# A change to a kernel

A Trainium2 kernel in raw Bass. Each change is traced through the code before it is run; then its result is given, and at the end why.

## The inputs

From the reference program:

~~~python
D_MODEL = 1024
BATCH = 1
SEQ = 2048
DEPTH = 1
DEC_BATCH = 8
DEC_SEQ = 1
PAST_LEN = 512
PAGE_SIZE = 128
D_MIX = D_MODEL
C_CONV = D_MIX // 2
N_HEADS = 8
HEAD_DIM = (D_MIX - C_CONV) // N_HEADS
N_KV_HEADS = 2
GROUP = N_HEADS // N_KV_HEADS
CONV_W = 31
N_IDX_HEADS = 4
IDX_DIM = 64
TOPK_MAX = 256
N_META = 16
NUM_BUCKETS = 32
MAX_DISTANCE = 128
Q_BLOCK = 128
EPS = 1e-6
LN_EPS = 1e-5
PROJ_SIZES = (C_CONV, C_CONV, C_CONV,
              N_HEADS * HEAD_DIM, N_KV_HEADS * HEAD_DIM,
              N_KV_HEADS * HEAD_DIM, N_HEADS * HEAD_DIM,
              N_IDX_HEADS * IDX_DIM, IDX_DIM, N_IDX_HEADS)
PROJ_SPLITS = tuple(int(s) for s in np.cumsum(PROJ_SIZES)[:-1])
D_IN = int(sum(PROJ_SIZES))
kernel_name = "hymba_conformer_dsa_decode_step"
_drawn_inputs = setup_inputs
def setup_inputs(seed: int = 0) -> dict:
    key = jax.random.key(seed)
    ks = jax.random.split(key, 17)
    n_pages = PAST_LEN // PAGE_SIZE
    n_pool = (DEC_BATCH * n_pages * 5) // 4
    nrm = jax.random.normal
    page_table = jax.random.permutation(ks[6], n_pool)[:DEC_BATCH * n_pages].reshape(DEC_BATCH, n_pages).astype(jnp.int32)
    return {
        "x_prompt": nrm(ks[0], (BATCH, SEQ, D_MODEL), jnp.float32),
        "x_sample": nrm(ks[1], (DEC_BATCH, DEC_SEQ, D_MODEL), jnp.float32),
        "cache_k": nrm(ks[2], (DEPTH, n_pool, PAGE_SIZE, N_KV_HEADS, HEAD_DIM), jnp.float32),
        "cache_v": nrm(ks[3], (DEPTH, n_pool, PAGE_SIZE, N_KV_HEADS, HEAD_DIM), jnp.float32),
        "cache_idx_k": nrm(ks[4], (DEPTH, n_pool, PAGE_SIZE, IDX_DIM), jnp.float32),
        "state_conv": 0.5 * nrm(ks[5], (DEPTH, DEC_BATCH, CONV_W - 1, C_CONV), jnp.float32),
        "page_table": page_table,
        "meta_tokens": nrm(ks[7], (N_META, D_MODEL), jnp.float32),
        "rel_bias": 0.5 * nrm(ks[8], (NUM_BUCKETS, N_HEADS), jnp.float32),
        "norm_g": 1.0 + 0.05 * nrm(ks[9], (DEPTH, D_MODEL), jnp.float32),
        "w_in": nrm(ks[10], (DEPTH, D_MODEL, D_IN), jnp.float32) * D_MODEL ** -0.5,
        "conv_w": nrm(ks[11], (DEPTH, CONV_W, C_CONV), jnp.float32) * CONV_W ** -0.5,
        "conv_b": 0.02 * nrm(ks[12], (DEPTH, C_CONV), jnp.float32),
        "conv_ln_g": 1.0 + 0.05 * nrm(ks[13], (DEPTH, C_CONV), jnp.float32),
        "conv_ln_b": 0.02 * nrm(ks[14], (DEPTH, C_CONV), jnp.float32),
        "w_out": nrm(ks[15], (DEPTH, D_MIX, D_MODEL), jnp.float32) * D_MIX ** -0.5,
        "final_norm_g": 1.0 + 0.05 * nrm(ks[16], (D_MODEL,), jnp.float32),
    }
def setup_inputs(seed=0):
    import zlib
    import numpy as np
    out = dict(_drawn_inputs(seed))
    spreads = {}
    factors = {'rel_bias': 3.731, 'conv_b': 5.936, 'conv_ln_g': 3.434, 'conv_ln_b': 8.0}
    for name, (base, spread) in spreads.items():
        noise = np.random.default_rng([zlib.crc32(name.encode()), seed]).standard_normal(out[name].shape)
        drawn = base * np.exp(spread * noise) if base else spread * noise
        out[name] = __import__('jax').numpy.asarray(drawn.astype(out[name].dtype))
    for name, factor in factors.items():
        out[name] = (out[name] * factor).astype(out[name].dtype)
    return out
~~~

## The kernel

This version passes the check below. Parts that the changes do not touch are left out, as marked.

~~~python
import concourse.bass as bass
from concourse import mybir
from contextlib import ExitStack
import math
import numpy as np
f32 = mybir.dt.float32
f32r = mybir.dt.float32r
bf16 = mybir.dt.bfloat16
i32 = mybir.dt.int32
ALU = mybir.AluOpType
ACT = mybir.ActivationFunctionType
AX = mybir.AxisListType
D = 1024
KC = D // 128
SEQ, META = 2048, 16
LP = SEQ + META
P = 128
# ... lines 18 to 20 left out
SROW, NS = 32, 8
C = 512
# ... lines 23 to 123 left out
def project_norm_and_keys(nc, t, mem):
# ... lines 125 to 135 left out
    with ExitStack() as ctx:
        sb = lambda n, s, d=f32: ctx.enter_context(nc.sbuf_tensor(n, s, d))
        sem = lambda n: ctx.enter_context(nc.semaphore(n))
# ... lines 139 to 176 left out
        def _(sp):
# ... lines 178 to 185 left out
            def write_natural(i):
                sp.wait_ge(nat_done, i + 1)
                n = natst[:, i % 2]
                for p0, rows, what in ([(0, P, "p")] if i < LAST else [(0, LREM, "p"), (SROW, NS, "s")]):
                    r = slice(i * P, i * P + rows)
# ... lines 191 to 193 left out
                    q = slice(p0, p0 + rows)
# ... lines 195 to 393 left out
def project_and_select(nc, t, mem):
# ... lines 395 to 404 left out
    with ExitStack() as ctx:
        sb = lambda n, s, d=f32: ctx.enter_context(nc.sbuf_tensor(n, s, d))
        sem = lambda n: ctx.enter_context(nc.semaphore(n))
# ... lines 408 to 463 left out
        def made(eng, m):
# ... lines 465 to 490 left out
        def _(sp):
# ... lines 492 to 494 left out
            def store_staged(m):
# ... lines 496 to 507 left out
                made(sp, m)
                if kind in ("iq", "q"):
                    if kind == "iq" and hh == 1 and j == 0 and b == 0:
                        sp.wait_ge(pe_job, max(x for x in score_jobs if jobs[x][1] in GROUPS[1]) + 1)
                    for part_no, src in enumerate((hst, lst)):
                        for side in range(2):
                            rows = slice(64 * side, 64 * side + 64)
                            to = slice(64 * part_no, 64 * part_no + 64)
                            if kind == "iq":
                                sp.dma_start(iqs[to, 2 * j + side, cols].bitcast(f32),
                                             src[rows, s, 0:k * P].bitcast(f32)).then_inc(out_s[s], 16)
                            else:
                                head = j + 4 * side
                                sp.dma_start(t.d_q[tiles[0]:tiles[-1] + 1, to, head, :].rearrange("i p t -> p i t"),
                                             src[rows, s, 0:k * P].bitcast(f32).rearrange("p (i t) -> p i t", t=P))\
# ... lines 523 to 605 left out
        def _(act):
# ... lines 607 to 617 left out
            for n, job in enumerate(jobs):
# ... lines 619 to 632 left out
                if job[0] == "proj":
# ... lines 634 to 636 left out
                    if kind == "ub":
                        if j or h:
                            made(act, max(m for m, s in enumerate(staged_jobs) if s[0] < n and s[1] == "ua"))
# ... lines 640 to 643 left out
                    if m >= 2:
                        made(act, m - 2)
                        slot_free(act, m - 2)
                    if kind in ("iq", "q"):
                        if h == 0 and b == 0:
# ... lines 649 to 654 left out
                            else:
                                for side in range(2):
                                    rows = slice(64 * side, 64 * side + 64)
                                    nc.scalar.activation(qpad[rows, j + 4 * side::NS * NH + NH], cols[rows],
# ... lines 659 to 698 left out
        def _(pe):
# ... lines 700 to 705 left out
            for n, job in enumerate(jobs):
# ... lines 707 to 732 left out
                elif job[0] == "uT":
                    m = stage_of_u[job[1:]]
                    made(pe, m)
# ... lines 736 to 985 left out
def attend_and_convolve(nc, t, mem):
    pairs = [(LAST, GRP - 1)] + [(i, j) for i in TILE_ORDER[1:] for j in range(GRP)]
    sides = lambda p: 2 if p else 1
# ... lines 989 to 991 left out
    NP_ = len(pairs)
# ... lines 993 to 996 left out
    for p, (i, j) in enumerate(pairs):
        ujobs += [("L", p, side, a, k) for side in range(sides(p)) for a, k in bank_pieces(i)]
# ... lines 999 to 1001 left out
    def groups(p):
        n = nblk(pairs[p][0])
        g = -(-n // per(p))
        ends = [-(-n * e // g) for e in range(g + 1)]
        return [(b, e - b) for b, e in zip(ends, ends[1:])]
    u_pieces = lambda p: [(side, a, k) for side in range(sides(p)) for a, k in bank_pieces(pairs[p][0])]
    ptjobs = [("page", 0), ("page", 1), ("own", 0)] + [("page", b) for b in range(2, NS)] + [("sT", 0), ("sP", 0)]
    for p, (i, j) in enumerate(pairs):
        ptjobs += [("T", p, b, k) for b, k in groups(p)]
# ... lines 1011 to 1016 left out
    pt_no = {j: n for n, j in enumerate(ptjobs)}
    tjobs = [j for j in ptjobs if j[0] == "T"]
    t_no = {j: n for n, j in enumerate(tjobs)}
    pv_after = lambda p: NS + 1 + sum(len(groups(x)) for x in range(p + 1))
    tile_no = {i: n for n, i in enumerate(TILE_ORDER)}
    band0 = lambda i: max(0, (i - 1) * P)
    LW = LAST * P
    with ExitStack() as ctx:
        sb = lambda n, s, d=f32: ctx.enter_context(nc.sbuf_tensor(n, s, d))
        sem = lambda n: ctx.enter_context(nc.semaphore(n))
        kh, kl = mem.kh, mem.kl
        vs = sb("vs", [128, NT, 128])
        L = sb("L", [128, 4, LW])
        L0 = L[:, :, :].rearrange("p b c -> p (b c)")[:, 0:NT * P]
        Lrow = lambda b, a, e: L0[:, a:e] if b == 0 else L[:, b, a:e]
        yc = mem.big[:, 0:NW * P].rearrange("p (n c) -> p n c", c=P)
        early = yc[:, :, :].rearrange("p n c -> p (n c)")
        band = sb("band", [128, NH, 2 * P])
        bm = sb("bm", [128, 2, NH, 2 * P])
        q16 = sb("q16", [128, NKV, P], f32r)
        band16 = sb("band16", [128, P + LREM])
        mask = sb("mask", [128, 2, LP], bf16)
        qt = sb("qt", [128, 2, NH, P], f32r)
        gate = sb("gate", [128, 2, GRP, P])
        pts = sb("pts", [128, 2, 8 * P])
        key_part = lambda b: pts[:, b % 3 // 2, b % 3 % 2 * 4 * P:][:, 0:4 * P]
        rb = sb("rb", [128, 2, GRP, P])
        mix = sb("mix", [128, 2, GRP, P])
        es = sb("es", [128, 2, NH])
        ri = sb("ri", [128, 2, NH])
        rx = mem.big[:, NW * P:NW * P + GRP * 2 * HD].rearrange("p (g a d) -> p g a d", g=GRP, a=2)
        mx = sb("mx", [128, 4, 8])
        nm = sb("nm", [128, 4])
        bc = early[0:32, 0:LS]
        sS = early[0:NS * NH, LS:2 * LS]
        m16 = early[0:NS, 2 * LS:3 * LS]
        qp = early[:, 3 * LS:3 * LS + NS * NS * NH].rearrange("p (a b) -> p a b", a=NS)
        rel = sb("rel", [32, NH])
        relrep = sb("relrep", [32, NS, NH])
        own = early[0:NS, 3 * LS + NS * NS * NH:3 * LS + NS * NS * NH + 256]
        ownT = sb("ownT", [128, NS])
        flags_at = 3 * LS + NS * NS * NH + 256
        m16b = early[0:NS, flags_at:flags_at + LS // 2 + 1].bitcast(bf16)[:, 0:LS]
        smx, ssum = sb("smx", [NS * NH, 1]), sb("ssum", [NS * NH, 1])
        spick = sb("spick", [NS * NH, NS])
        sown = sb("sown", [NS, NS * NH])
        som = sb("som", [128, GRP, NS])
        uw = mem.uw[:, :].rearrange("p (n c) -> p n c", c=2 * QA)
        ht = sb("ht", [128, WIN, 2 * QA])
        flip = sb("flip", [128, 2, 128])
        cbt = sb("cbt", [128, P])
        spare = uw[:, :, :].rearrange("p a b -> p (a b)")
        cT = spare[:, 0:2 * C].rearrange("p (s g t) -> p s g t", s=2, t=P)
        y2 = spare[:, 2 * C:2 * C + (NS + 1) * P].rearrange("p (n c) -> p n c", c=P)
        s1, s2 = sb("s1", [128, 2, NS + 1]), sb("s2", [128, 2, NS + 1])
        mean, var, rs = sb("mean", [128, 2, NS + 1]), sb("var", [128, 2, NS + 1]), sb("rs", [128, 2, NS + 1])
        ve, mhalf = sb("ve", [128, NS + 1]), sb("mhalf2", [128, NS + 1])
        s1_done, sub_done, y2_done, s2_done, rs_done, turn_zero = [sem(x) for x in
            ("s1_done", "sub_done", "y2_done", "s2_done", "rs_done", "turn_zero")]
        ptab = mem.ptab
        U = ctx.enter_context(nc.psum_tensor("psU", [128, 2, 512], f32))
        PT = ctx.enter_context(nc.psum_tensor("psT", [128, 2, 8 * P], f32))
        OT = ctx.enter_context(nc.psum_tensor("psO", [128, 2, 512], f32))
        logits_bank = lambda n: U[:, n % 2]
        sample_logits = U[:, :, :].rearrange("p a b -> p (a b)")
        kpage = key_pages(mem)
        vpage = L[:, 2:4, :].rearrange("p a b -> p (a b)")[:, 0:NS * NPAGE * 128].rearrange("p (n d) -> p n d", d=128)
        c_in, band_in, v_in, s_in, pg_in = sem("c_in2"), sem("band_in"), sem("v_in"), sem("s_in"), mem.pg_in
        vp_in = sem("vp_in")
        q_in = [sem(f"q_in{s}") for s in range(2)]
# ... lines 1087 to 1093 stand in the diff
        vpp_in = sem("vpp_in")
        spick_done, som_done, pad_done = sem("spick_done"), sem("som_done"), sem("pad_done")
        q16_zero, mix_zero, b16_in = sem("q16_zero"), sem("mix_zero"), sem("b16_in")
        uw_in, ht_in, uw_zero, pstep, fc_in, conv_out = [sem(x) for x in
            ("uw_in", "ht_in", "uw_zero", "pstep", "fc_in", "conv_out")]
# ... lines 1099 to 1104 stand in the diff
                return at[:, NWP - 1:NW]
            return at[:, 0:WPT * LAST].rearrange("p (w i) c -> p w i c", i=LAST)[:, :, NORM[k][0]:NORM[k][1] + 1]
        def norm_flat(k, at):
            return at[:, 0:NS + 1] if NORM[k][0] == LAST else at[:, 0:2 * WPT].rearrange("p (w i) -> p w i", i=2)
        norm_count = lambda k: NS + 1 if NORM[k][0] == LAST else 2 * WPT
        turned = {i: n for n, i in enumerate(i for tiles in NORM for i in tiles)}
        block = ctx.enter_context(nc.Block())
        hp = NS * NPAGE // 2
        masks_loaded = lambda n: 16 * (n // 2 + (1 if n % 2 else NH))
        q_loaded = lambda n: 16 * (n // 2 + (1 if n % 2 else 2))
        def tile_of_step(p):
            return pairs[p][0] if 0 <= p < NP_ and pairs[p][1] == GRP - 1 else None
        @block.sync
        def _(sp):
            sp.dma_start(qp[:, :, :].rearrange("p a b -> p (a b)"), t.d_qs).then_inc(s_in, 16)
            sp.dma_start(own[:, 0:128], t.nk_s[0, :, 0].rearrange("b n d -> b (n d)")).then_inc(s_in, 16)
            sp.dma_start(own[:, 128:256], t.nv_s[0, :, 0].rearrange("b n d -> b (n d)")).then_inc(s_in, 16)
            sp.dma_start(m16b[:, :], t.d_mask[LAST, SROW:SROW + NS, 0:LS]).then_inc(s_in, 16)
            sp.dma_start(bc[:, :], t.consts[0:32, NCONST + BANDX:NCONST + BANDX + LS]).then_inc(c_in, 16)
            sp.dma_start(rel[:, :], t.rel_bias).then_inc(c_in, 16)
            def load_tile(n):
                i = TILE_ORDER[n]
                s = n % 2
                if n >= 2:
                    sp.wait_ge(tile_done, n - 1)
                if n == 0:
                    sp.wait_ge(q16_zero, 1)
                    for side in range(NKV):
                        at = slice(64 * side, 64 * side + 64)
                        sp.dma_start(q16[:, side, at].rearrange("p (h t) -> p h t", t=LREM).bitcast(f32),
                                     t.d_q[i, :, GRP * side:GRP * side + GRP, 0:LREM]).then_inc(q_in[s], 16)
                    for h in range(NH):
                        sp.dma_start(mask[h * LREM:(h + 1) * LREM, s, 0:LP], t.d_mask[i, 0:LREM, 0:LP]).then_inc(m_in[s], 16)
                else:
                    sp.dma_start(qt[:, s].bitcast(f32), t.d_q[i]).then_inc(q_in[s], 16)
                sp.dma_start(gate[:, s], t.d_ga[:, :, i * P:(i + 1) * P].rearrange("c p t -> p c t")).then_inc(g_in[s], 16)
                if n and i >= 2:
                    sp.dma_start(mask[:, s, 0:width(i)], t.d_mask[i, :, 0:width(i)]).then_inc(m_in[s], 16)
            def load_windows(q):
                if q:
                    sp.wait_ge(pe_pt, last_conv(q - 1))
                else:
                    sp.wait_ge(uw_zero, 1)
                    sp.wait_ge(pe_pt, pt_no["page", NS - 1] + 1)
                main = WPT * LAST
                for r in range(2):
                    b = 2 * q + r
                    a0, a1, a2 = CB * r, CB * r + WIN, CB * r + WROWS
                    u = t.d_un[b].rearrange("p s c -> p (s c)")
                    sp.dma_start(ht[a0:a2, :, :].rearrange("p m c -> p (m c)"),
                                 bass.AP(t.d_cw.tensor, b * HROWS * CB, [[CB, WROWS], [1, WIN * CB]])).then_inc(ht_in, 16)
                    sp.dma_start(uw[a1:a2, 0:main, :].rearrange("p (w i) c -> p w (i c)", w=WPT),
                                 u[:, CB:(LAST + 1) * CB].rearrange("(w p) x -> p w x", p=WIN)).then_inc(uw_in, 16)
                    sp.dma_start(uw[a1:a2, main, :], u[0:WIN, NT * CB:USLOT * CB]).then_inc(uw_in, 16)
                    sp.dma_start(uw[a0:a1, LAST:main, :].rearrange("p (w i) c -> p w (i c)", w=WPT - 1),
                                 u[0:P - WIN, CB:(LAST + 1) * CB].rearrange("(w p) x -> p w x", p=WIN)).then_inc(uw_in, 16)
                    sp.dma_start(uw[a0:a1, 0:LAST, :].rearrange("p i c -> p (i c)"), u[P - WIN:P, 0:LAST * CB]).then_inc(uw_in, 16)
                    sp.dma_start(uw[a0:a1, main, :], u[P - WIN:P, LAST * CB:NT * CB]).then_inc(uw_in, 16)
                    sp.dma_start(uw[a0 + 2:a1, NWP:NW, :],
                                 t.state_conv[0, :, :, CB * b:CB * b + CB].rearrange("b k c -> k b c")).then_inc(uw_in, 16)
                    sp.dma_start(uw[a1:a1 + 1, NWP:NW, :], t.d_un[b:b + 1, SROW:SROW + NS, NT, :]).then_inc(uw_in, 16)
            load_tile(0)
            for h in range(NH):
                sp.dma_start(band16[h * LREM:(h + 1) * LREM, :],
                             bass.AP(t.d_r.tensor, P - 1 + h * BANDX, [[NH * BANDX - 1, LREM], [1, P + LREM]])).then_inc(b16_in, 16)
            sp.dma_start(band[:, :, :], bass.AP(t.d_r.tensor, P - 1, [[NH * BANDX - 1, P], [BANDX, NH], [1, 2 * P]])).then_inc(band_in, 16)
            sp.dma_start(vs[:, 0:LAST, :], t.nv_p[0, 0, 0:LAST * P].rearrange("(i p) n d -> p i (n d)", p=P)).then_inc(v_in, 16)
            sp.dma_start(vs[0:LREM, LAST, :], t.nv_p[0, 0, LAST * P:LP].rearrange("p n d -> p (n d)")).then_inc(v_in, 16)
            load_known_pages(sp, range(hp, 2 * hp), mem.numbers, t.cache_v, vpage, vp_in)
# ... lines 1174 to 1198 left out
            for p in range(NP_ + 3):
# ... lines 1200 to 1202 left out
                for k, tiles in enumerate(NORM):
                    if p == TURN_STEP[k] + 1:
                        for i in tiles:
                            n = turned[i]
                            sp.wait_ge(act_pt, act_copies(("Y", k, i)))
                            sp.dma_start(t.d_y[:, :, i * P:(i + 1) * P].rearrange("g c t -> c g t"), cT[:, n % 2]).then_inc(cT_out[n % 2], 16)
                x = p - TURN_STEP[-1] - 2
                if x == 0:
                    sp.wait_ge(pe_pt, pt_no["Y", len(NORM) - 1, NORM[-1][-1]] + 1)
# ... lines 1212 to 1225 left out
        def _(pool):
# ... lines 1227 to 1251 left out
                    pool.wait_ge(b16_in, 16 * NH)
                    G.tensor_tensor(out=bm[:, s, 0, 0:k], in0=band16[:, :], in1=mask[:, s, a:a + k], op=ALU.add).then_inc(bm_ready, 1)
                    return
                G.tensor_tensor(out=bm[:, s, :, 0:k], in0=band[:, :, j0:j0 + k],
                                in1=mask[:, s, a:a + k].unsqueeze(1).to_broadcast([128, NH, k]), op=ALU.add).then_inc(bm_ready, 1)
            def squares(k):
                n = norm_count(k)
                pool.wait_ge(sub_done, k + 1)
                if k == 0:
                    G.memset(cT[:, 0], 0.0).then_inc(turn_zero, 1)
                else:
                    pool.wait_ge(s2_done, k)
                if NORM[k][0] == LAST:
                    to = y2[:, 0:n, :]
                else:
                    to = y2[:, 0:n, :].rearrange("p (w i) c -> p w i c", i=2)
                G.tensor_tensor(out=to, in0=norm_windows(k, yc), in1=norm_windows(k, yc), op=ALU.mult).then_inc(y2_done, 1)
            def inverse_deviation(k):
                n = norm_count(k)
                pool.wait_ge(act_pt, act_copies(("V", k)))
                chained(G.tensor_scalar(ve[:, 0:n], var[:, k % 2, 0:n], 1.0, LN_EPS, ALU.mult, ALU.add))
                G.tensor_tensor(out=rs[:, k % 2, 0:n], in0=ve[:, 0:n], in1=mhalf[:, 0:n], op=ALU.pow).then_inc(rs_done, 1)
            chained(G.memset(mhalf[:, :], -0.5))
            mask_step = [0, 0] + [first_step(n - 1) + 1 for n in range(2, NT)]
            for p in range(NP_):
                for k in range(len(NORM)):
                    if SQ_STEP[k] + 1 == p:
                        inverse_deviation(k)
                    if SUM_STEP[k] + 2 == p:
                        squares(k)
                for n in range(NT):
                    if mask_step[n] == p:
                        band_mask(n)
        @block.scalar
        def _(act):
            A = nc.scalar
            def evac(job, out, src):
                act.wait_ge(pe_pt, pt_no[job] + 1)
                A.activation(out, src, ACT.Copy).then_inc(act_pt, 1)
            def page_keys(b):
                if b >= 3:
                    act.wait_ge(pe_pv, b - 2)
                evac(("page", b), key_part(b), PT[:, pt_no["page", b] % 2, 0:4 * P])
            page_keys(0)
            page_keys(1)
            evac(("own", 0), ownT[:, :], PT[:, pt_no["own", 0] % 2, 0:NS])
            for b in range(2, NS):
                page_keys(b)
            act.wait_ge(c_in, 32)
            A.activation(relrep[:, :, :], rel[:, :].unsqueeze(1).to_broadcast([32, NS, NH]), ACT.Copy).then_inc(rel_done, 1)
            act.wait_ge(s_in, 64)
            A.activation(m16[:, :], m16b[:, :], ACT.Copy, scale=-NEG, bias=NEG).then_inc(m16_done, 1)
            act.wait_ge(s_neg, 1)
            A.activation(sS[:, :], sS[:, :], ACT.Exp, bias=smx[:, :], accum_out=ssum[:, :]).then_inc(s_exp, 1)
            act.wait_ge(pe_pv, NS)
            evac(("sT", 0), pts[:, 0, 0:256], PT[:, pt_no["sT", 0] % 2, 0:256])
            evac(("sP", 0), sown[:, :], PT[0:NS, pt_no["sP", 0] % 2, 0:NS * NH])
            def exps(p, side):
                i, j = pairs[p]
                n = tile_no[i]
                if p == first_step(n) and side == 0 and n >= 2:
                    act.wait_ge(ri_ready, n - 1)
                act.wait_ge(nm_ready, sides_before(p) + side + 1)
                b = (2 * p + side) % 4
                A.activation(Lrow(b, 0, width(i)), Lrow(b, 0, width(i)), ACT.Exp, bias=nm[:, b:b + 1],
                             accum_out=es[:, n % 2, j % GRP + 4 * side:j % GRP + 4 * side + 1]).then_inc(exp_done, 1)
            exps(0, 0)
            for p, (i, j) in enumerate(pairs):
                for e, (b, k) in enumerate(groups(p)):
# ... lines 1321 to 1328 stand in the diff
                    if len(groups(p)) <= 2:
                        exps(p + 1, 0)
                    exps(p + 1, 1)
                if p and j == GRP - 1:
                    n = tile_no[i]
                    if n >= 2:
                        act.wait_ge(tile_done, n - 1)
                    evac(("R", p), rb[:, n % 2].rearrange("p c t -> p (c t)"), PT[:, pt_no["R", p] % 2, 0:4 * P])
                for k, tiles in enumerate(NORM):
                    if SUM_STEP[k] == p:
                        evac(("M", k), mean[:, k % 2, 0:norm_count(k)], PT[:, pt_no["M", k] % 2, 0:norm_count(k)])
                for k, tiles in enumerate(NORM):
                    if SQ_STEP[k] == p:
                        evac(("V", k), var[:, k % 2, 0:norm_count(k)], PT[:, pt_no["V", k] % 2, 0:norm_count(k)])
                for k, tiles in enumerate(NORM):
                    if TURN_STEP[k] == p:
                        for i in tiles:
                            n, job = turned[i], ("Y", k, i)
                            pt = PT[:, pt_no[job] % 2, 0:4 * P]
                            if n >= 2:
                                act.wait_ge(cT_out[n % 2], 16 * (n // 2))
                            if i == LAST:
                                act.wait_ge(turn_zero, 1)
                                act.wait_ge(pe_pt, pt_no[job] + 1)
                                A.activation(cT[:, n % 2, :, SROW:SROW + NS],
                                             pt[:, P:P + NS * CC].rearrange("p (s g) -> p g s", g=CC), ACT.Copy)
                                evac(job, cT[:, n % 2, :, 0:WIN], pt[:, 0:P].rearrange("p (g o) -> p g o", o=WIN)[:, :, ::-1])
                            else:
                                evac(job, cT[:, n % 2].rearrange("p g (w o) -> p w g o", o=WIN),
                                     pt.rearrange("p (w g o) -> p w g o", g=CC, o=WIN)[:, :, :, ::-1])
        @block.vector
        def _(dve):
            V = nc.vector
            dr = V.drain
            TT = lambda out, a, b, op: V.tensor_tensor(out=out, in0=a, in1=b, op=op)
            job = u_no["S", 0]
            dve.wait_ge(pe_u, job + 1)
            V.tensor_copy(sS[:, :], sample_logits[0:NS * NH, 0:LS]).then_inc(dve_u, 1)
            dr()
            V.tensor_reduce(smx[:, :], sS[:, :], AX.X, ALU.max, negate=True).then_inc(s_neg, 1)
            dve.wait_ge(s_exp, 1)
            V.reciprocal(ssum[:, :], ssum[:, :])
            dr()
            V.tensor_scalar(sS[:, :], sS[:, :], ssum[:, 0:1], None, ALU.mult).then_inc(s_norm, 1)
            dr()
            V.tensor_scalar(spick[:, :], part(mem.cst, "e8t")[0:NS * NH, 0:NS], sS[:, PAST:LS], None, ALU.mult).then_inc(spick_done, 1)
            V.memset(L0[:, LP:NT * P], 0.0).then_inc(pad_done, 1)
            def sample_out():
                dve.wait_ge(pe_pv, NS + 1)
                for side in range(2):
# ... lines 1379 to 1384 stand in the diff
                    dve.wait_ge(fc_in, 80)
                dve.wait_ge(pe_pt, pt_no["C", e] + 1)
                TT(yc[:, :, c].rearrange("p n a -> p a n"), pt[:, 0:k * NW].rearrange("p (a n) -> p a n", n=NW),
                   cbt[:, c].unsqueeze(2).to_broadcast([128, k, NW]), ALU.add).then_inc(conv_out, 1)
            def sums(k):
                V.tensor_reduce(norm_flat(k, s1[:, k % 2]), norm_windows(k, yc), AX.X, ALU.add).then_inc(s1_done, 1)
            def subtract_mean(k):
                y, n = norm_windows(k, yc), norm_count(k)
                dve.wait_ge(act_pt, act_copies(("M", k)))
                TT(y, y, norm_flat(k, mean[:, k % 2]).unsqueeze(len(y.shape) - 1).to_broadcast(y.shape), ALU.subtract).then_inc(sub_done, 1)
            def square_sums(k):
                n = norm_count(k)
                dve.wait_ge(y2_done, k + 1)
                V.tensor_reduce(s2[:, k % 2, 0:n], y2[:, 0:n, :], AX.X, ALU.add).then_inc(s2_done, 1)
            def normalise(k):
                y = norm_windows(k, yc)
                dve.wait_ge(rs_done, k + 1)
                TT(y, y, norm_flat(k, rs[:, k % 2]).unsqueeze(len(y.shape) - 1).to_broadcast(y.shape), ALU.mult).then_inc(yn_done, 1)
            def finish(n):
                i = TILE_ORDER[n]
                s = n % 2
                dve.wait_ge(g_in[s], 16 * (n // 2 + 1))
                if n == 0:
                    dve.wait_ge(mix_zero, 1)
                    dve.wait_ge(pe_pv, pv_after(0))
                    TT(mix[:, s, :, 0:LREM], OT[:, s, 0:GRP * LREM].rearrange("p (c t) -> p c t", t=LREM), gate[:, s, :, 0:LREM], ALU.mult)
                    TT(mix[:, s, :, SROW:SROW + NS], som[:, :, :], gate[:, s, :, SROW:SROW + NS], ALU.mult)
                    dr().then_inc(tile_done, 1)
                    return
                dve.wait_ge(act_pt, act_copies(("R", last_step(n))))
                if n >= 2:
                    dve.wait_ge(mix_out[s], 16 * (n // 2))
                TT(rb[:, s], rb[:, s], gate[:, s], ALU.mult)
                dr()
                dve.wait_ge(pe_pv, pv_after(last_step(n)))
                TT(mix[:, s], OT[:, s, :].rearrange("p (c t) -> p c t", t=P), rb[:, s], ALU.mult)
                dr().then_inc(tile_done, 1)
            def invert(n):
                V.reciprocal(ri[:, n % 2, :], es[:, n % 2, :])
                dr()
                V.tensor_copy(rx[:, :, :, :], ri[:, n % 2, :].rearrange("p (a g) -> p g a", a=NKV).unsqueeze(3)
                              .to_broadcast([128, GRP, NKV, HD])).then_inc(ri_ready, 1)
            for p, (i, j) in enumerate(pairs):
                n = tile_no[i]
                s = n % 2
                if p == first_step(n):
# ... lines 1431 to 1436 stand in the diff
                    for a, k in bank_pieces(i):
                        job = u_no["L", p, side, a, k]
                        u = logits_bank(job)
                        dve.wait_ge(pe_u, job + 1)
                        bs = band0(i)
                        spans = [(a, min(a + k, bs), mask[:, s, :]), (max(a, bs), a + k, None)]
                        spans = [x for x in spans if x[0] < x[1]]
                        for x0, x1, far in spans:
                            in1 = mask[:, s, x0:x1] if far is not None else bm[:, s, head, x0 - bs:x1 - bs]
                            last = V.tensor_tensor_reduce(out=Lrow(b, x0, x1), in0=u[:, x0 - a:x1 - a], in1=in1,
# ... lines 1447 to 1454 stand in the diff
                    nn = tile_no[pairs[p - 1][0]]
                    dve.wait_ge(exp_done, sides_before(p))
                    invert(nn)
                if p >= 2 and pairs[p - 2][1] == GRP - 1:
                    finish(tile_no[pairs[p - 2][0]])
                for e, (q, a, k) in enumerate(CONV_JOBS):
                    if CONV_STEP[e] == p - 1:
                        convolved(e, q, a, k)
                for k in range(len(NORM)):
                    if TURN_STEP[k] == p:
                        normalise(k)
                    if SQ_STEP[k] == p:
                        square_sums(k)
                    if SUM_STEP[k] + 2 == p:
                        subtract_mean(k)
                    if SUM_STEP[k] == p:
                        sums(k)
                if p == 0:
                    dve.wait_ge(exp_done, 1)
# ... lines 1474 to 1479 stand in the diff
        @block.tensor
        def _(pe):
            ident = part(mem.cst, "ident")
            T = nc.tensor
            def take_u(job):
                n = u_no[job]
                if job[0] == "L":
                    pe.wait_ge(dve_u, max(first_logits, n - 1))
                    return logits_bank(n)
                return sample_logits
            def take_pt(job):
                n = pt_no[job]
                if n >= 2:
                    back = ptjobs[n - 2]
                    if back[0] == "C":
# ... lines 1495 to 1500 stand in the diff
            def page(b):
                pt = take_pt(("page", b))
                for g in range(NPAGE):
                    last = T.transpose(pt[:, g * P:(g + 1) * P], kpage[:, b * NPAGE + g, :], ident)
                last.then_inc(pe_pt, 1)
            page(0)
            page(1)
            pe.wait_ge(s_in, 64)
            T.transpose(take_pt(("own", 0))[:, 0:NS], own[:, 0:128], ident[0:NS, 0:NS]).then_inc(pe_pt, 1)
            for b in range(NS):
                pe.wait_ge(act_pt, act_copies(("page", b)))
                T.matmul(S[0:NS * NH, 0:PAST], qp[:, b, :], key_part(b), start=(b == 0), stop=False).then_inc(pe_pv, 1)
                if b + 2 < NS:
                    page(b + 2)
            pe.wait_ge(c_in, 32)
            pe.wait_ge(m16_done, 1)
            pe.wait_ge(rel_done, 1)
            e8 = part(mem.cst, "e8")[0:NS, :]
            rr = relrep[:, :, :].rearrange("p b h -> p (b h)")
            T.matmul(S[0:NS * NH, 0:PAST], e8, m16[:, 0:PAST], start=False, stop=False)
            T.matmul(S[0:NS * NH, 0:PAST], rr, bc[:, 0:PAST], start=False, stop=True)
            for b in range(NS):
                T.matmul(S[0:NS * NH, PAST:LS], qp[:, b, :], ownT[:, b:b + 1], start=(b == 0), stop=False)
            T.matmul(S[0:NS * NH, PAST:LS], e8, m16[:, PAST:LS], start=False, stop=False)
            T.matmul(S[0:NS * NH, PAST:LS], rr, bc[:, PAST:LS], start=False, stop=True).then_inc(pe_u, 1)
            def logits(p, first, end):
                i, j = pairs[p]
                s = tile_no[i] % 2
                if p == first_step(tile_no[i]) and first == 0:
                    pe.wait_ge(q_in[s], q_loaded(tile_no[i]))
                if p == 0:
                    pe.wait_ge(dve_u, u_no["S", 0] + 1)
                    for a, k in bank_pieces(i):
                        u = take_u(("L", p, 0, a, k))
                        for side in range(NKV):
                            T.matmul(u[:, 0:k], q16[:, side, :], kh[:, side, a:a + k], start=(side == 0), stop=False)
                            last = T.matmul(u[:, 0:k], q16[:, side, :], kl[:, side, a:a + k], start=False, stop=(side == NKV - 1))
                        last.then_inc(pe_u, 1)
                    return
                for side, a, k in u_pieces(p)[first:end]:
                    q = qt[:, s, j + 4 * side, :]
                    u = take_u(("L", p, side, a, k))
                    T.matmul(u[:, 0:k], q, kh[:, side, a:a + k], start=True, stop=False)
                    T.matmul(u[:, 0:k], q, kl[:, side, a:a + k], start=False, stop=True).then_inc(pe_u, 1)
            def transposes(p, b, k):
                pt = take_pt(("T", p, b, k))
                for side in range(sides(p)):
                    if b == 0:
                        pe.wait_ge(exp_done, sides_before(p) + side + 1)
                        if p == 0:
                            pe.wait_ge(ri_ready, 1)
                    for e in range(k):
                        last = T.transpose(pt[:, (side * k + e) * P:(side * k + e + 1) * P],
                                           Lrow((2 * p + side) % 4, (b + e) * P, (b + e + 1) * P), ident)
                last.then_inc(pe_pt, 1)
            def products(p, b, k):
# ... lines 1557 to 1562 stand in the diff
                        if p == 0:
                            last = T.matmul(OT[64 * side:64 * side + 64, 0, 0:GRP * LREM], vs[0:rows, b + e, 64 * side:64 * side + 64],
                                            pts[0:rows, t_no[job] % 2, e * P + 64 * side:e * P + 64 * side + 64],
                                            start=(b + e == 0), stop=(b + e == nblk(i) - 1))
                            continue
                        last = T.matmul(OT[64 * side:64 * side + 64, tile_no[i] % 2, j * P:(j + 1) * P],
                                        vs[0:rows, b + e, 64 * side:64 * side + 64],
                                        pts[0:rows, t_no[job] % 2, (side * k + e) * P:(side * k + e + 1) * P],
                                        start=(b + e == 0), stop=(b + e == nblk(i) - 1))
                last.then_inc(pe_pv, 1)
            def convolve(e, q, a, k):
                pt = take_pt(("C", e))
                if a == 0:
                    pe.wait_ge(ht_in, 32 * (q + 1))
                    pe.wait_ge(uw_in, 224 * (q + 1))
                for x in range(k):
                    for g in range(4):
                        r, c = g // 2, QA * (g % 2) + a + x
                        last = T.matmul(pt[WIN * g:WIN * g + WIN, x * NW:(x + 1) * NW], ht[64 * r:64 * r + WROWS, :, c],
                                        uw[64 * r:64 * r + WROWS, :, c], start=True, stop=True,
                                        tile_position=(64 * r, WIN * g))
                last.then_inc(pe_pt, 1)
            def mean_of(job, x, n):
                T.matmul(take_pt(job)[:, 0:n], flip[:, 1, :], x, start=True, stop=True).then_inc(pe_pt, 1)
            def turn(k, i):
                pt = take_pt(("Y", k, i))
                if i == LAST:
                    T.transpose(pt[:, 0:P], yc[:, NWP - 1, :], ident)
                    for s in range(NS):
                        last = T.matmul(pt[:, P + s * CC:P + (s + 1) * CC], yc[:, NWP + s, :],
                                        flip[:, 0, 0::WIN], start=True, stop=True)
                else:
                    for w in range(WPT):
                        last = T.transpose(pt[:, w * P:(w + 1) * P], yc[:, w * LAST + i, :], ident)
                last.then_inc(pe_pt, 1)
            logits(0, 0, len(u_pieces(0)))
            pe.wait_ge(s_norm, 1)
            pt = take_pt(("sT", 0))
            for g in range(NPAGE):
                last = T.transpose(pt[:, g * 64:(g + 1) * 64], sS[:, g * P:(g + 1) * P], ident[0:64, 0:64])
            last.then_inc(pe_pt, 1)
            pe.wait_ge(spick_done, 1)
            T.matmul(take_pt(("sP", 0))[0:NS, 0:NS * NH], spick[:, :], ident[0:64, 0:64], start=True, stop=True).then_inc(pe_pt, 1)
            pe.wait_ge(act_pt, act_copies(("sP", 0)))
            pe.wait_ge(vp_in, 16 * hp)
            pe.wait_ge(vpp_in, 16 * hp)
            T.matmul(OT[:, 0, 0:NS * NH], own[:, 128:256], sown[:, :], start=True, stop=False, skip_group_check=True)
            for b in range(NS):
                for g in range(NPAGE):
                    last = T.matmul(OT[:, 0, b * NH:(b + 1) * NH], vpage[:, b * NPAGE + g, :],
                                    pts[:, 0, g * 64 + b * NH:g * 64 + (b + 1) * NH], start=False,
                                    stop=(b == NS - 1 and g == NPAGE - 1), skip_group_check=True)
            last.then_inc(pe_pv, 1)
            pe.wait_ge(v_in, 32)
            pe.wait_ge(pad_done, 1)
            for p, (i, j) in enumerate(pairs):
                gs = groups(p)
                more = len(u_pieces(p + 1)) if p + 1 < NP_ else 0
                if more:
                    logits(p + 1, 0, 2)
                transposes(p, *gs[0])
                if more > 2:
                    logits(p + 1, 2, 4)
                if len(gs) > 1:
                    transposes(p, *gs[1])
                if more > 4:
                    logits(p + 1, 4, 6)
                if p == 0:
                    pe.wait_ge(som_done, 1)
                elif j == 0 and tile_no[i] >= 2:
                    pe.wait_ge(tile_done, tile_no[i] - 1)
                for e, g in enumerate(gs):
                    products(p, *g)
                    if e == 0 and more > 6:
                        logits(p + 1, 6, more)
                    if e + 2 < len(gs):
                        transposes(p, *gs[e + 2])
                if p and j == GRP - 1:
                    n = tile_no[i]
                    pe.wait_ge(ri_ready, n + 1)
                    pt = take_pt(("R", p))
                    for jj in range(GRP):
                        last = T.transpose(pt[:, jj * P:(jj + 1) * P], rx[:, jj].rearrange("p a d -> p (a d)"), ident)
                    last.then_inc(pe_pt, 1)
# ... lines 1647 to 1667 left out
def mix_out(nc, t, mem):
    order = [i for b in BLOCKS for i in b]
    NB = len(BLOCKS)
    with ExitStack() as ctx:
        sb = lambda n, s, d=f32: ctx.enter_context(nc.sbuf_tensor(n, s, d))
        sem = lambda n: ctx.enter_context(nc.semaphore(n))
# ... lines 1674 to 1713 left out
        def _(sp):
# ... lines 1715 to 1730 left out
            def load_x(n):
# ... lines 1732 to 1736 left out
                for p0, rows, what, r0 in tile_rows(i):
                    src = {"meta": t.meta_tokens, "x": t.x_prompt[0], "sample": t.x_sample[:, 0, :]}[what]
                    sp.dma_start(xr[p0:p0 + rows, n % 2, :], src[r0:r0 + rows, :]).then_inc(x_in[n % 2], 16)
# ... lines 1740 to 1753 left out
            for n, i in enumerate(order):
# ... lines 1755 to 1762 left out
                rows = [(META, P - META, "p", 0)] if i == 0 else \
                    ([(0, LREM, "p", LAST * P - META), (SROW, NS, "s", 0)] if i == LAST else [(0, P, "p", i * P - META)])
                for p0, r, what, r0 in rows:
# ... lines 1766 to 1902 left out
        def _(pe):
            T = nc.tensor
# ... lines 1905 to 2030 left out
~~~

## The check

Each version is built for the chip and then run in the instruction-level simulator with its race detector on. The run must end, and the outputs must be finite and agree with the reference within bounds. A version can fail by a data race, a semaphore race, a deadlock, NaN or inf, wrong values, a read of memory that it has not written, or a refusal by the build. The simulator fills memory that was never written with NaN and refuses most reads of bytes that still belong to an earlier tile.

## Change 1, to the kernel above

~~~diff
--- before.py
+++ after.py
@@ -1087,7 +1087,7 @@
         m_in = [sem(f"m_in{s}") for s in range(2)]
         g_in = [sem(f"g_in{s}") for s in range(2)]
         pe_u, dve_u = sem("pe_u"), sem("dve_u")
-        pe_pt, act_pt, pe_pv = sem("pe_pt"), sem("act_pt"), sem("pe_pv")
+        pe_pt, act_pt, pe_pv, dve_pt = sem("pe_pt"), sem("act_pt"), sem("pe_pv"), sem("dve_pt")
         nm_ready, exp_done, ri_ready, bm_ready, tile_done = sem("nm_ready"), sem("exp_done"), sem("ri_ready"), sem("bm_ready"), sem("tile_done")
         mix_out = [sem(f"mix_out{s}") for s in range(2)]
         rel_done, m16_done, s_neg, s_exp, s_norm = sem("rel_done"), sem("m16_done"), sem("s_neg"), sem("s_exp"), sem("s_norm")
@@ -1099,6 +1099,7 @@
         cT_out = [sem(f"cT_out{s}") for s in range(2)]
         yn_done = sem("yn_done")
         last_conv = lambda q: pt_no["C", (q + 1) * PER_Q - 1] + 1
+        second_no = lambda job: t_no[job] + 1 - len(groups(0))
         act_copies = lambda job: 1 + sum(1 for j in ptjobs[:pt_no[job]] if j[0] != "C")
         def norm_windows(k, at):
             if NORM[k][0] == LAST:
@@ -1321,8 +1322,7 @@
                     job = ("T", p, b, k)
                     n = t_no[job]
                     act.wait_ge(pe_pv, NS + 1 + max(0, n - 1))
-                    m = sides(p) * k * P
-                    evac(job, pts[:, n % 2, 0:m], PT[:, pt_no[job] % 2, 0:m])
+                    evac(job, pts[:, n % 2, 0:k * P], PT[:, pt_no[job] % 2, 0:k * P])
                     if e == 0 and len(groups(p)) > 2 and p + 1 < NP_:
                         exps(p + 1, 0)
                 if p + 1 < NP_:
@@ -1379,6 +1379,13 @@
                     rows = slice(64 * side, 64 * side + 64)
                     V.tensor_copy(som[rows, :, :], OT[rows, 0, 0:NS * NH].rearrange("p (b g h) -> p g h b", b=NS, g=2)[:, side])
                 dr().then_inc(som_done, 1)
+            def second_side(p, g):
+                b, k = groups(p)[g]
+                job = ("T", p, b, k)
+                n = t_no[job]
+                dve.wait_ge(pe_pt, pt_no[job] + 1)
+                dve.wait_ge(pe_pv, NS + 1 + max(0, n - 1))
+                V.tensor_copy(pts[:, n % 2, k * P:2 * k * P], PT[:, pt_no[job] % 2, k * P:2 * k * P]).then_inc(dve_pt, 1)
             def convolved(e, q, a, k):
                 c, pt = slice(q * QA + a, q * QA + a + k), PT[:, pt_no["C", e] % 2]
                 if e == 0:
@@ -1431,6 +1438,8 @@
                     dve.wait_ge(bm_ready, n + 1)
                 if p >= 2:
                     dve.wait_ge(pe_pv, pv_after(p - 2))
+                made, emptied = 0, 0
+                turns = len(groups(p - 1)) if p >= 2 else 0
                 for side in range(sides(p)):
                     head, b = (j + 4 * side if p else 0), (2 * p + side) % 4
                     m = 0
@@ -1447,8 +1456,14 @@
                                                           scale=1.0, scalar=3 * NEG, op0=ALU.add, op1=ALU.max, accum_out=mx[:, b, m:m + 1])
                             m += 1
                         last.then_inc(dve_u, 1)
+                        made += 1
+                        if made in (2, 4) and emptied < min(turns, made // 2) and made < len(u_pieces(p)):
+                            second_side(p - 1, emptied)
+                            emptied += 1
                     dr()
                     V.tensor_reduce(nm[:, b:b + 1], mx[:, b, 0:m], AX.X, ALU.max, negate=True).then_inc(nm_ready, 1)
+                for g in range(emptied, turns):
+                    second_side(p - 1, g)
                 if p == 0:
                     sample_out()
                 if p >= 2 and pairs[p - 1][1] == GRP - 1:
@@ -1474,6 +1489,8 @@
                     V.reciprocal(ri[:, 0, 0:1], es[:, 0, GRP - 1:GRP])
                     dr()
                     V.tensor_scalar(L0[:, 0:LP], L0[:, 0:LP], ri[:, 0, 0:1], None, ALU.mult).then_inc(ri_ready, 1)
+            for g in range(len(groups(NP_ - 1))):
+                second_side(NP_ - 1, g)
             dve.wait_ge(exp_done, sides_before(NP_))
             invert(NT - 1)
             finish(NT - 1)
@@ -1495,6 +1512,8 @@
                         pe.wait_ge(conv_out, back[1] + 1)
                     else:
                         pe.wait_ge(act_pt, act_copies(back))
+                        if back[0] == "T" and back[1]:
+                            pe.wait_ge(dve_pt, second_no(back))
                 return PT[:, n % 2]
             pe.wait_ge(pg_in, 16 * 2 * hp)
             S = take_u(("S", 0))
@@ -1557,6 +1576,8 @@
                 i, j = pairs[p]
                 job = ("T", p, b, k)
                 pe.wait_ge(act_pt, act_copies(job))
+                if p:
+                    pe.wait_ge(dve_pt, second_no(job))
                 for e in range(k):
                     rows = min(P, width(i) - (b + e) * P)
                     for side in range(2):
~~~

### Trace

1. The diff, hunk by hunk.
- Hunk 1 declares semaphore `dve_pt`.
- Hunk 2 adds `second_no(job) = t_no[job] + 1 - len(groups(0))`.
- Hunk 3 narrows the ScalarE copy of a "T" job from `sides(p) * k * P` columns to `k * P`; it touches `PT` and `pts`.
- Hunk 4 adds `second_side`: VectorE waits on `pe_pt` and `pe_pv`, copies columns `k*P:2*k*P` of `PT[:, pt_no % 2]` into `pts[:, n % 2]`, increments `dve_pt`.
- Hunk 5 adds the counters `made`, `emptied`, `turns`.
- Hunk 6 calls `second_side(p - 1, ...)` after logit pieces 2 and 4, and the rest after the side loop.
- Hunk 7 calls `second_side` for the last pair after the loop.
- Hunk 8 makes `take_pt` wait on `dve_pt` when the job two back is "T" with p > 0.
- Hunk 9 makes `products` wait on `dve_pt` for p > 0.

2. Coverage. For p = 0, `sides` is 1, so `k * P` is the old width and no second side exists; `turns` is 0 for p < 2. For p ≥ 1 `transposes` writes block `side * k + e`, so side 0 is columns `0:k*P` and side 1 is `k*P:2*k*P`. The two copies together write what the old copy wrote, and `products` reads `(side * k + e) * P`. Operands are fp32, one PSUM input, SBUF output, legal on VectorE.

3. Counts on `dve_pt`. `tjobs` lists pair 0's groups first, so the first group of pair 1 has `t_no = len(groups(0))` and `second_no = 1`. VectorE issues pair p−1's groups in order g = 0, 1, ... during step p, and pair `NP_ - 1` in the tail. One increment per job in `tjobs` order gives the count that `second_no` expects.

4. Slot reuse. The write to `pts[:, n % 2]` waits for `pe_pv >= NS + 1 + max(0, n - 1)`. `pe_pv` takes NS = 8 increments from the pages, one from the sample products, then one per T job, so 9 + (n−1) means products of job n−2 are complete. `take_pt` waits for both readers of job n−2 before TensorE overwrites the `PT` slot. `products` waits for both copies. These orderings are closed by hunks 4, 8 and 9.

5. Does the new wait form a cycle? Let q be TensorE's step; VectorE handles logits of pair q+1 and second sides of pair q together. `take_u` waits `dve_u >= n - 1`, which is piece n−2 evacuated. TensorE order: pieces 0,1; T(g0); pieces 2,3; T(g1); pieces 4,5; products g0; pieces 6 onward; T(g2); products g1; and so on.
- With 8 pieces (2 sides, 4 banks): VectorE runs 0, 1, ss(g0), 2, 3, ss(g1), 4 to 7, then ss(g2) onward. ss(g0) needs T(g0), issued after piece 1. ss(g1) needs T(g1), issued after piece 3, which needs pieces 0,1 only. Products g0 needs ss(g0), done. T(g2) needs ss(g0), products g2 needs ss(g2), which follows pieces 6,7, already issued after products g0. ss(g2) needs products g0. No cycle.
- With 2 pieces: `made < len(u_pieces(p))` fails at 2, so all second sides follow the side loop; TensorE issued both pieces first.
- With 4 pieces: ss(g0) after piece 1, ss(g1) after the loop; pieces 2,3 precede T(g1).
- The tail handles the last pair before `invert`, and TensorE's "R" job waits for `ri_ready` only after its products.
`bank_pieces` and the C, M, V, Y job order are left out; on the printed lines the waits resolve.

6. Do ScalarE and VectorE read one PSUM bank together? `PT` is `[128, 2, 8 * P]` fp32: each slot is 1024 columns, 4096 bytes, two banks of 512 columns, the boundary at column 512. ScalarE reads columns `0:128k`, VectorE reads `128k:256k`, both on all 128 partitions.
- k = 4: columns 0:512 and 512:1024, separate banks.
- k = 3: 0:384 in the first bank; 384:768 starts in the first bank.
- k = 2: 0:256 and 256:512, both in the first bank.
- k = 1: 0:128 and 128:256, both in the first bank.

7. Does k < 4 occur for p ≥ 1? `per` and `nblk` are left out, but 2·k·128 ≤ 1024 bounds k by 4 for two sides. `groups` cuts n blocks into g parts with `ends = ceil(n*e/g)`. With `per` 4: n = 16 gives 4,4,4,4; n = 5 gives ends 0,3,5, so k = 3 and 2; n = 6 gives 3,3; n = 1 gives 1. The masks are loaded to `width(i)` per tile and one call of `exps` stands under the test `len(groups(p)) <= 2`, so block counts vary over tiles; any count not a multiple of 4 yields a group with k < 4. Such groups occur on many pairs.

8. Is there an order between the two reads? ScalarE's `evac` waits `pe_pv` and `pe_pt >= pt_no[job] + 1`. `second_side` waits on the same two values. `second_side` has no wait on `act_pt`, and ScalarE has no wait on `dve_pt`. Indirect paths: ScalarE's `nm_ready` wait for `exps(p + 1, 0)` stands after the evac of g0 or after all evacs, so it does not put ss(g0) before that evac. In the other direction, VectorE's `exp_done >= sides_before(p)` wait covers exps of pair p−1, which ScalarE issues before the evacs of that pair, and it stands after the second sides. The `pe_u` waits ahead of ss(g0) cover pieces 0,1, issued before T(g0). For the 2-piece case, VectorE reaches ss(g0) having waited on nothing later than T(g0) itself. Both reads are released by the same `pe_pt` increment.

9. The Trainium skill, "PSUM — Partial Sum Buffer", states that two different engines on one bank and quadrant at once collide, a ScalarE read with a VectorE read included, even at disjoint columns, and that guarding must go by bank, not address. This kernel is raw Bass, so only the written semaphores separate them, and step 8 found none.

10. Neighbours on VectorE. `second_side` touches `pts` and `PT`, which adjacent `tensor_tensor_reduce` and `tensor_reduce` instructions do not read or write. `convolved` reads `PT` for a C job on the same engine, guarded by `pe_pt`. No instruction with a wait was removed. The SBUF writes to `pts` from the two engines are disjoint in bytes.

11. Weighing. Counts, coverage and slot reuse hold, and no cycle appears. The one fault is the unordered pair of reads of the same `PT` bank by ScalarE and VectorE, first met at the first two-sided group with k < 4. The remaining doubt is whether the detector flags read against read in one bank; the check names PSUM bank conflicts as races. The forecast is a data race of that kind.

Verdict before the run: it fails with a data race (chance of passing: 17 in 100).

### Result

The version failed with a data race.

~~~text
PsumBankConflict: PSUM bank conflict (core 0): DVE READ(psT) and the earlier Activation READ(psT) both use PSUM bank 4, partitions 0-31, and nothing orders them: the earlier instruction is Activation instruction #552 and engine DVE is only synchronized with Activation instructions through #550.
Prior Instruction I-10551 : ACT Activation wait:S[pe_pt]>=40 out=[dt.float32@pts_set:[[2048, 128], [1, 384]]] in=[dt.float32@psT_set+1024:[[2048, 128], [1, 384]], 0, 1, 0] func=ActivationFunctionType.Copy  update:S[act_pt]++1
Current Instruction I-11607 : DVE TensorCopy wait:S[pe_pv]>=30 out=[dt.float32@pts_set+384:[[2048, 128], [1, 384]]] in=[dt.float32@psT_set+1408:[[2048, 128], [1, 384]]]  update:S[dve_pt]++1
~~~

## Trying a fix

Steps 6 and 8 found it: the message shows k = 3. Activation (`pe_pt` >= 40, slot 1) reads psT from 1024; DVE (`pe_pv` >= 30) reads from 1408 = 1024 + 384, the same bank 4. Starting side 1 at column 512 separates their banks.

~~~diff
--- before.py
+++ after.py
@@ -1386,5 +1386,5 @@
                 dve.wait_ge(pe_pt, pt_no[job] + 1)
                 dve.wait_ge(pe_pv, NS + 1 + max(0, n - 1))
-                V.tensor_copy(pts[:, n % 2, k * P:2 * k * P], PT[:, pt_no[job] % 2, k * P:2 * k * P]).then_inc(dve_pt, 1)
+                V.tensor_copy(pts[:, n % 2, k * P:2 * k * P], PT[:, pt_no[job] % 2, 4 * P:(4 + k) * P]).then_inc(dve_pt, 1)
             def convolved(e, q, a, k):
                 c, pt = slice(q * QA + a, q * QA + a + k), PT[:, pt_no["C", e] % 2]
@@ -1570,5 +1570,5 @@
                             pe.wait_ge(ri_ready, 1)
                     for e in range(k):
-                        last = T.transpose(pt[:, (side * k + e) * P:(side * k + e + 1) * P],
+                        last = T.transpose(pt[:, (4 * side + e) * P:(4 * side + e + 1) * P],
                                            Lrow((2 * p + side) % 4, (b + e) * P, (b + e + 1) * P), ident)
                 last.then_inc(pe_pt, 1)
~~~

Side 1 now fills columns 512 to 512 + 128k of its slot, and VectorE reads just those. ScalarE stays within the first 512, because k is at most 4 for two sides. Each slot already has 1024 columns, and `pts` keeps its layout for `products`. No wait or count changes, and `take_pt` still waits for both readers. The remaining risk is a second fault later in the run, perhaps around the left-out job order. A pass is likely. Chance of passing: 90 in 100.

The patched version passed the check.

The pass confirms that the new layout leaves no bank conflict and that the unchanged waits still end. The patch cures the fault with no added order and gives up only the contiguous layout of the two sides in `PT`; it was not run on a chip. A `second_side` wait for `act_pt` at `act_copies(job)` would not be a safe substitute at the place where the calls stand. With four pieces a side, VectorE calls `second_side` for the second group before it raises `nm_ready` for side 0. For a pair with more than two groups, ScalarE waits for that `nm_ready` in `exps(p + 1, 0)` before it copies the second group, so the two engines would wait for each other. This is read from the code and was not run, and `bank_pieces` and `per` are left out. Neither of the patch's two edits was tested alone.

## Why change 1 failed

The rule comes from the Trainium skill, "PSUM — Partial Sum Buffer": two engines on one bank and quadrant at once collide, read against read and at disjoint columns included. Before the change, ScalarE alone emptied a "T" slot, so its copies had no second reader to be kept apart from.

On the chip the run can go wrong too, if both copies read the shared bank at the same time: the skill reports a `PSUM_COLLISION` error and wrong read data (not run here).

The trace in hindsight. The forecast before the run was right. Steps 6 and 8 decided it: the k = 3 row is the reported pair, and no wait orders the two reads. One remark in step 11 is false: the check as printed does not name PSUM bank conflicts, only data races and other faults; it is the message that shows a bank conflict being reported.

Step 7 rested on a guessed `per` of 4, since `per` and `nblk` are left out; the message confirms that k = 3 occurs. Step 5 rested on the left-out `bank_pieces` and job order; the patched version keeps the same waits and ends. Step 11's "first met at the first two-sided group with k < 4" cannot be checked without `TILE_ORDER`. The result settles step 11's doubt: the detector flags read against read in one bank.

To carry over. When one PSUM evacuation is split between ScalarE and VectorE with no wait between them, compute the columns and partitions that each engine reads for every group size the loop produces. Check each time that the two parts share no 512-fp32 bank on the same 32-partition quadrant.
